# A change to a kernel

A Trainium2 kernel in Tile. Each change is traced through the code before it is run; then its result is given, and at the end why.

## The inputs

From the reference program:

~~~python
D_MODEL = 1024
BATCH = 1
SEQ = 256
DEPTH = 2
N_A_LAYERS = DEPTH // 2
N_B_LAYERS = DEPTH - N_A_LAYERS
DN_HEADS = 8
DN_HEAD_K = 128
DN_HEAD_V = 128
DN_CONV = 4
DN_CHUNK = 64
DN_KEY_WIDTH = DN_HEADS * DN_HEAD_K
DN_VAL_WIDTH = DN_HEADS * DN_HEAD_V
DN_QKV_WIDTH = 2 * DN_KEY_WIDTH + DN_VAL_WIDTH
DN_IN_WIDTH = DN_QKV_WIDTH + DN_VAL_WIDTH + 2 * DN_HEADS
NSA_HEADS = 16
NSA_KV_GROUPS = 4
NSA_HEAD_DIM = 64
NSA_REP = NSA_HEADS // NSA_KV_GROUPS
NSA_WIDTH = NSA_HEADS * NSA_HEAD_DIM
N_BRANCH = 3
CMP_BLOCK = 32
CMP_STRIDE = 16
CMP_HIDDEN = 128
SEL_BLOCK = 64
SEL_TOPK = 16
WINDOW = 512
Q_BLOCK = 128
FORCED_SCORE = 1.0e4
NSA_IN_WIDTH = NSA_WIDTH + N_BRANCH * NSA_WIDTH + N_BRANCH * NSA_HEADS
SHARED_KV_WIDTH = N_BRANCH * 2 * NSA_KV_GROUPS * NSA_HEAD_DIM
ROPE_THETA = 10000.0
NORM_EPS = 1e-6
DEEPNORM_ALPHA = (2.0 * DEPTH) ** 0.25
DEEPNORM_BETA = (8.0 * DEPTH) ** -0.25
kernel_name = 'yoco_gdn_nsa_deepnorm_hybrid'
~~~

The reference program's inputs, by name, type and shape:

~~~text
x: float32 [1, 256, 1024]
a_w_in: float32 [1, 1024, 4112]
a_conv_w: float32 [1, 4, 3072]
a_a_log: float32 [1, 8]
a_dt_bias: float32 [1, 8]
a_norm_w: float32 [1, 128]
a_w_out: float32 [1, 1024, 1024]
a_ln_w: float32 [1, 1024]
a_ln_b: float32 [1, 1024]
s_w_kv: float32 [1024, 1536]
s_pe_k: float32 [32, 64]
s_pe_v: float32 [32, 64]
s_w1_k: float32 [32, 64, 128]
s_w2_k: float32 [128, 64]
s_w1_v: float32 [32, 64, 128]
s_w2_v: float32 [128, 64]
b_w_in: float32 [1, 1024, 4144]
b_w_out: float32 [1, 1024, 1024]
b_ln_w: float32 [1, 1024]
b_ln_b: float32 [1, 1024]
~~~

## The kernel

This version passes the check below. Parts that the changes do not touch are left out, as marked.

~~~python
import math
from contextlib import ExitStack
import numpy as np
import concourse.bass as bass
import concourse.tile as tile
from concourse import mybir
from concourse._compat import with_exitstack
F32 = mybir.dt.float32
F32R = mybir.dt.float32r
BF16 = mybir.dt.bfloat16
AF = mybir.ActivationFunctionType
ALU = mybir.AluOpType
AX = mybir.AxisListType
PSUM = bass.MemoryType.PSUM
P = 128
T = 256
D = 1024
NH = 8
SQRT2 = float((2.0 * 2) ** 0.25)
EPS = 1e-6
UNIT = 129 * 128
NRAW, NSPL, AHEAD, NPOOL, NWARM = 3, 8, 4, 320, 10
UNITS = "001101101101101101011111"
FA = [1] * 26
FB = [1] * 26
NEG = -1e30
C_ID, C_TRI, C_SUF, C_M16, C_BLK, NCON_A = 0, 128, 256, 384, 512, 520
C_CM0, C_CM1, C_ROW, C_BD, C_ROPE, C_KC, NCON_B = 0, 272, 544, 548, 552, 1064, 1192
def make_consts():
    c = np.zeros((P, NCON_A), np.float32)
    p = np.arange(P)[:, None]
    f = np.arange(P)[None, :]
    c[:, C_ID:C_ID + P] = p == f
    c[:, C_TRI:C_TRI + P] = p <= f
    c[:, C_SUF:C_SUF + P] = p > f
    c[:, C_M16:C_M16 + P] = (p // 32 == f // 32) & (p % 32 < 16) & (f % 32 >= 16)
    c[:, C_BLK:C_BLK + 8] = p // 16 == np.arange(8)[None, :]
    ca = c
    c = np.zeros((P, NCON_B), np.float32)
    cm = np.where(f <= p, np.float32(0), np.float32(NEG))
    n = np.arange(16)[None, :]
    for off, t in ((C_CM0, p), (C_CM1, p + P)):
        c[:, off:off + P] = cm
        c[:, off + P:off + 2 * P] = cm
        c[:, off + 256:off + 272] = np.where((n < 15) & (16 * n + 31 <= t), np.float32(0), np.float32(NEG))
    c[:, C_ROW:C_ROW + 1] = p >= 31
    c[:32, C_BD:C_BD + 2] = p[:32] // 16 == np.arange(2)[None, :]
    half = 32
    inv = (10000.0 ** (-np.arange(half, dtype=np.float64) / half)).astype(np.float32)
    def tab(pos):
        ang = pos.astype(np.float32)[:, None] * inv[None, :]
        co, si = np.cos(ang).astype(np.float32), np.sin(ang).astype(np.float32)
        return np.concatenate([co, co], 1), np.concatenate([-si, si], 1)
    for t in range(2):
        co, si = tab(np.arange(P) + t * P)
        s = np.float32(64 ** -0.5)
        for i, a in enumerate((co * s, si * s, co, si)):
            o = C_ROPE + (t * 4 + i) * 64
            c[:, o:o + 64] = a
    co, si = tab(np.minimum(np.arange(16) * 16 + 31, 255))
    for i, a in enumerate((co, si)):
        a = np.concatenate([a.T, a.T], 0)
        c[:, C_KC + i * 64:C_KC + (i + 1) * 64] = np.tile(a, (1, 4))
    return ca, c
@with_exitstack
def trunk(ctx: ExitStack, tc: tile.TileContext, I: dict, out: bass.AP, dbg=None):
    nc = tc.nc
    V, S, G, PE = nc.vector, nc.scalar, nc.gpsimd, nc.tensor
    cp = ctx.enter_context(tc.tile_pool(name="cp", bufs=1))
    ring = ctx.enter_context(tc.tile_pool(name="ring", bufs=4))
    xp_ = ctx.enter_context(tc.tile_pool(name="xp", bufs=1))
    sm = ctx.enter_context(tc.tile_pool(name="sm", bufs=2))
    dr = ctx.enter_context(tc.tile_pool(name="dr", bufs=1, space=bass.MemoryType.DRAM))
    ph = ExitStack()
    pj = ph.enter_context(tc.tile_pool(name="pj", bufs=3, space=PSUM))
    pg = ph.enter_context(tc.tile_pool(name="pg", bufs=5, space=PSUM))
    b8 = ph.enter_context(tc.tile_pool(name="b8", bufs=7))
    b4 = ph.enter_context(tc.tile_pool(name="b4", bufs=3))
    wk = ph.enter_context(tc.tile_pool(name="wk", bufs=3))
    def big(name, shape, dt=F32):
        return b8.tile(shape, dt, tag="b8", name=name)
    def xtile(tag, name, dt=F32R, shape=(P, 8, T)):
        return xp_.tile(list(shape), dt, tag=tag, name=name)
    def bank(name):
        return pg.tile([P, 512], F32, tag="pg", name=name)
    def pjb(name):
        return pj.tile([P, 512], F32, tag="pj", name=name)
    def dump(name, ap):
        if dbg is not None and name in dbg:
            nc.sync.dma_start(dbg[name], ap)
    order = ([("wqkv", i) for i in range(24)] + [("wz", i) for i in range(8)] +
             [("wo", i) for i in range(8)] + [("skv", i) for i in range(4, 12)] +
             [("skv", i) for i in range(0, 4)] + [("bq", i) for i in range(4)] +
             [("w1", i) for i in range(4)] + [("bq", i) for i in range(4, 8)] +
             [("bz", i) for i in range(24)] + [("bo", i) for i in range(8)])
    index = {k: i for i, k in enumerate(order)}
    raws, splits = {}, {}
    state = {"l": 0, "s": 0}
    def load_to(n):
        while state["l"] < min(n, len(order)):
            k = order[state["l"]]
            t = ring.tile([P, 1024], F32, tag="raw", name=f"raw_{k[0]}_{k[1]}", bufs=NRAW)
            nc.sync.dma_start(t, I[k[0]][k[1]])
            raws[k] = t
            state["l"] += 1
    def split_to(n):
        while state["s"] < min(n, len(order)):
# ... lines 108 to 113 left out
            h = ring.tile([P, 1024], F32R, tag="whi", name=f"hi_{k[0]}_{k[1]}", bufs=NSPL)
            l = ring.tile([P, 1024], F32R, tag="wlo", name=f"lo_{k[0]}_{k[1]}", bufs=NSPL)
# ... lines 116 to 118 left out
            splits[k] = (h, l)
    def get(k):
        split_to(index[k] + AHEAD)
        return raws[k] if k[0] == "w1" else splits[k]
    def fm_part(ps, k, half, ah, al_):
        wh, wl = get(k)
        wh = wh.rearrange("p (k f) -> p k f", k=8)
        wl = wl.rearrange("p (k f) -> p k f", k=8)
        for kt in range(4 * half, 4 * half + 4):
            PE.matmul(ps[:, 0:T], wh[:, kt, :], ah[:, kt, :], start=kt == 0, stop=False)
            PE.matmul(ps[:, 0:T], wh[:, kt, :], al_[:, kt, :], start=False, stop=False)
            PE.matmul(ps[:, 0:T], wl[:, kt, :], ah[:, kt, :], start=False, stop=kt == 7)
    def proj_fm(k, ah, al_, name):
        ps = pjb(name)
        for half in range(2):
            fm_part(ps, k, half, ah, al_)
        return ps
    def tm_part(ps, k, part, t, ah, al_):
        wh, wl = get(k)
        wh = wh.rearrange("p (k f) -> p k f", k=2)
        wl = wl.rearrange("p (k f) -> p k f", k=2)
        tt = slice(t * P, (t + 1) * P)
        for k4 in range(2):
            kt = part * 2 + k4
            PE.matmul(ps, ah[:, kt, tt], wh[:, k4, :], start=kt == 0, stop=False)
            PE.matmul(ps, al_[:, kt, tt], wh[:, k4, :], start=False, stop=False)
            PE.matmul(ps, ah[:, kt, tt], wl[:, k4, :], start=False, stop=kt == 7)
    fills = []
    def fill(n):
        for _ in range(n):
            while fills and fills.pop(0)():
                pass
    def add_tm(w, c, ts_, ah, al_, done):
        pst = {}
        def unit(part, t):
            if part == 0:
                pst[t] = pjb(f"p{w}{c}{t}")
            tm_part(pst[t], (w, 4 * c + part), part, t, ah, al_)
            if part == 3:
                done(c, t, pst[t])
        for part in range(4):
            for t in ts_:
                fills.append(lambda part=part, t=t: unit(part, t))
    xT = xtile("x1", "xT", F32)
    wba = cp.tile([P, 8, 16], F32, name="wba")
# ... lines 164 to 167 left out
    al = cp.tile([P, 2, NH], F32, name="al")
    nc.scalar.dma_start(al, I["al"].partition_broadcast(P))
    con = cp.tile([P, NCON_A], F32, name="con")
    nc.gpsimd.dma_start(con, I["ca"])
    cw = cp.tile([P, 24, 4], F32, name="cw")
    nc.gpsimd.dma_start(cw, I["cw"])
    load_to(2)
    nw = cp.tile([P, 1], F32, name="nw")
# ... lines 176 to 178 left out
    ones = cp.tile([P, 1], F32, name="ones")
    V.memset(ones, 1.0)
    mhalf = cp.tile([P, 16], F32, name="mhalf")
    G.memset(mhalf, -0.5)
    phalf = cp.tile([P, 16], F32, name="phalf")
    G.memset(phalf, 0.5)
    xh = xtile("xh", "xh")
    xl = xtile("xl", "xl")
    for q in range(4):
        c = slice(2 * q, 2 * q + 2)
        S.copy(xh[:, c, :], xT[:, c, :])
        V.tensor_tensor(xl[:, c, :], xT[:, c, :], xh[:, c, :].bitcast(F32), op=ALU.subtract)
    gps = bank("gps")
    warm = wk.tile([P, 512], BF16, tag="dg", name="warm", bufs=2)
# ... lines 193 to 199 left out
    ba = wk.tile([16, T], F32, tag="sq", name="ba", bufs=2)
# ... lines 201 to 204 left out
    ea = cp.tile([P, NH], F32, name="ea")
    S.activation(ea, al[:, 0, :], AF.Exp)
    beta = cp.tile([P, 2, NH], F32, name="beta")
# ... lines 208 to 210 left out
    s_ = cp.tile([P, 2, NH], F32, name="s_")
    V.tensor_tensor(s_, lg[:, :, 1, :], al[:, 1:2, :].to_broadcast([P, 2, NH]), op=ALU.add)
    na = cp.tile([P, 2, NH], F32, name="na")
    V.tensor_scalar(na, s_, -1.0, None, op0=ALU.mult)
    V.tensor_tensor(na, na, s_, op=ALU.min)
    e_ = cp.tile([P, 2, NH], F32, name="e_")
    S.activation(e_, na, AF.Exp)
    y_ = cp.tile([P, 2, NH], F32, name="y_")
# ... lines 219 to 221 left out
    y2 = cp.tile([P, 2, NH], F32, name="y2")
    V.tensor_tensor(y2, y_, y_, op=ALU.mult)
    po = cp.tile([P, 2, NH], F32, name="po")
# ... lines 225 to 230 left out
    g = cp.tile([P, 2, NH], F32, name="g")
# ... lines 232 to 236 left out
    gc = cp.tile([P, 24], F32, name="gc")
    def decay():
        PE.matmul(cps[:, 0:16], tri, g.rearrange("p t h -> p (t h)"), start=True, stop=True)
        PE.matmul(cps[:, 16:24], con[:, C_SUF:C_SUF + P], g[:, 0, :], start=True, stop=True)
        V.tensor_copy(gc, cps[:, 0:24])
        for q in range(2):
            hs = slice(4 * q, 4 * q + 4)
            rows = [bank(f"gr{q}{t}") for t in range(2)]
            for t in range(2):
                for h in range(4):
                    u = t * NH + 4 * q + h
                    PE.transpose(rows[t][:, h * P:(h + 1) * P], gc[:, u:u + 1].to_broadcast([P, P]), ident)
            r3 = [r.rearrange("p (h i) -> p h i", h=4) for r in rows]
            def col(o):
                return gc[:, o + 4 * q:o + 4 * q + 4, None].to_broadcast([P, 4, P])
            V.tensor_tensor(E1[:, hs, 0:P], r3[0], col(0), op=ALU.subtract)
            V.tensor_tensor(E1[:, hs, P:T], r3[1], col(16), op=ALU.add)
            V.tensor_tensor(E2[:, hs, :], r3[1], col(8), op=ALU.subtract)
            for e in (E1[:, hs, 0:P], E2[:, hs, :]):
                G.affine_select(e, e, pattern=[[0, 4], [1, P]], base=0, channel_multiplier=-1,
                                compare_op=ALU.is_ge, fill=NEG)
        for q in range(2):
            hs = slice(4 * q, 4 * q + 4)
            S.activation(E1[:, hs, :], E1[:, hs, :], AF.Exp)
            S.activation(E2[:, hs, :], E2[:, hs, :], AF.Exp)
    E1 = big("E1", [P, NH, T])
    E2 = b4.tile([P, NH, P], F32, tag="b4", name="E2")
    def conv_silu(ps, hd, dst=None):
        y = wk.tile([P, T], F32, tag="cv", name=f"cv{hd}", bufs=6)
        xs = wk.tile([P, T], F32, tag="xs", name=f"xs{hd}", bufs=3)
        S.copy(xs, ps[:, 0:T])
        S.activation(y, ps[:, 0:T], AF.Copy, scale=cw[:, hd, 3:4])
        for i in (2, 1, 0):
            s = 3 - i
            V.scalar_tensor_tensor(y[:, s:], xs[:, 0:T - s], cw[:, hd, i:i + 1], y[:, s:],
                                   op0=ALU.mult, op1=ALU.add)
        S.activation(y if dst is None else dst, y, AF.Silu)
        return y
    kf = big("kf", [P, NH, T])
    MT1 = big("MT1", [P, NH, T])
    MT2 = b4.tile([P, NH, P], F32, tag="b4", name="MT2")
    AT1, AT2 = E1, E2
    ssk = cp.tile([P, NH, 2], F32, name="ssk")
    sb = cp.tile([P, NH, 2], F32, name="sb")
    nk = cp.tile([P, NH, 2], F32, name="nk")
    scrM = dr.tile([2 * NH * UNIT], F32, name="scrM")
    scrX = dr.tile([2, P, 256], F32, name="scrX")
    def diag_ap(t):
        return bass.AP(tensor=t.tensor, offset=t.offset, ap=[[16 * 128 + 16, 128], [128, 16], [1, 16]])
    def post_k(h):
        kk = bank(f"kk{h}")
        PE.matmul(kk[:, 0:T], kf[:, h, 0:P], kf[:, h, :], start=True, stop=True)
        PE.matmul(kk[:, T:T + P], kf[:, h, P:T], kf[:, h, P:T], start=True, stop=True)
        for t in range(2):
            dg = wk.tile([P, P], F32, tag="dg", name=f"dg{h}{t}", bufs=2)
            V.tensor_tensor_reduce(out=dg, in0=kk[:, t * T:t * T + P], in1=ident, scale=1.0, scalar=0.0,
                                   op0=ALU.mult, op1=ALU.add, accum_out=ssk[:, h, t:t + 1])
        V.tensor_scalar_add(ssk[:, h, :], ssk[:, h, :], EPS)
        G.tensor_tensor(nk[:, h, :], ssk[:, h, :], phalf[:, 0:2], op=ALU.pow)
        V.reciprocal(sb[:, h, :], ssk[:, h, :])
        V.tensor_tensor(sb[:, h, :], sb[:, h, :], beta[:, :, h], op=ALU.mult)
        V.scalar_tensor_tensor(MT1[:, h, :], kk[:, 0:T], sb[:, h, 0:1], E1[:, h, :], op0=ALU.mult, op1=ALU.mult)
        V.scalar_tensor_tensor(MT2[:, h, :], kk[:, T:T + P], sb[:, h, 1:2], E2[:, h, :],
                               op0=ALU.mult, op1=ALU.mult)
        if h % 4 == 3:
            for t in range(2):
                src = MT1[:, h - 3:h + 1, 0:P] if t == 0 else MT2[:, h - 3:h + 1, :]
                d = bass.AP(tensor=scrM.tensor, offset=scrM.offset + (t * NH + h - 3) * UNIT,
                            ap=[[128, 128], [UNIT, 4], [1, 128]])
                nc.gpsimd.dma_start(d, src)
    Vt = big("Vt", [P, 2, NH, P])
    vfs = {}
    def post_v(h):
        vt = bank(f"vt{h}")
        for t in range(2):
            PE.transpose(vt[:, t * P:(t + 1) * P], vfs[h][:, t * P:(t + 1) * P], ident)
        for t in range(2):
            S.activation(Vt[:, t, h, :], vt[:, t * P:(t + 1) * P], AF.Copy, scale=nk[:, h, t:t + 1])
    for h in range(NH):
        ps = proj_fm(("wqkv", 2 * h), xh, xl, f"pv{h}")
        if h == 0:
            decay()
        else:
            post_k(h - 1)
        vfs[h] = conv_silu(ps, 2 * NH + h)
        ps = proj_fm(("wqkv", 2 * h + 1), xh, xl, f"pk{h}")
        if h:
            post_v(h - 1)
        conv_silu(ps, h, kf[:, h, :])
    ya = wk.tile([P, 2, 16, 16], F32, tag="Y", name="ya", bufs=4)
    yb = wk.tile([P, 2, 16, 16], F32, tag="Y", name="yb", bufs=4)
    Bd, Xs, XsT, fs_ = ya[:, 0], ya[:, 1], yb[:, 0], yb[:, 1]
    G.memset(Xs, 0.0)
    for r in range(16):
        G.memset(Xs[:, r, r:r + 1], 1.0)
    Xc = wk.tile([P, 2, 16, 16], F32, tag="Y", name="Xc", bufs=4)
    X = [None, None]
    blk = con[:, C_BLK:C_BLK + 8]
    m16 = con[:, C_M16:C_M16 + P][:, None, :].to_broadcast([P, NH, P])
    Ms, Ys = [None, None], {}
    lo, hi = slice(0, 64), slice(64, 128)
    def inv_substitute():
        nc.gpsimd.dma_start(Bd, diag_ap(scrM))
        for r in range(15):
            n = 15 - r
            tm = fs_
            V.tensor_tensor(tm[:, 0:n, 0:r + 1], Bd[:, r, r + 1:16].unsqueeze(2).to_broadcast([P, n, r + 1]),
                            Xs[:, r:r + 1, 0:r + 1].to_broadcast([P, n, r + 1]), op=ALU.mult)
            V.tensor_tensor(Xs[:, r + 1:16, 0:r + 1], Xs[:, r + 1:16, 0:r + 1], tm[:, 0:n, 0:r + 1],
                            op=ALU.subtract)
        V.tensor_copy(XsT, Xs.rearrange("p a b -> p b a"))
        nc.gpsimd.dma_start(scrX[0], Xs.rearrange("p a b -> p (a b)"))
        nc.gpsimd.dma_start(scrX[1], XsT.rearrange("p a b -> p (a b)"))
        for m in range(2):
            nc.gpsimd.dma_start(Xc[:, m], bass.AP(tensor=scrX.tensor, offset=scrX.offset + m * P * 256,
                                                  ap=[[16, 128], [2048, 16], [1, 16]]))
    def inv_expand(t):
        X[t] = big(f"X{t}", [P, 2, NH, P])
        for m in range(2):
            xo = X[t][:, m].rearrange("p u (b i) -> p u b i", b=8)
            V.tensor_tensor(xo, Xc[:, m, t * 8:(t + 1) * 8, None, :].to_broadcast([P, 8, 8, 16]),
                            blk[:, None, :, None].to_broadcast([P, 8, 8, 16]), op=ALU.mult)
        Ms[t] = b4.tile([P, NH, P], F32, tag="b4", name=f"Ms{t}")
        G.tensor_tensor(Ms[t], MT1[:, :, 0:P] if t == 0 else MT2, m16, op=ALU.mult)
    def inv_y16(t, q):
        yp = bank(f"yp{t}{q}")
        for h in range(4):
            PE.matmul(yp[:, h * P:(h + 1) * P], Ms[t][:, 4 * q + h, :], X[t][:, 0, 4 * q + h, :],
                      start=True, stop=True)
        Ys[t, q] = wk.tile([P, 4, P], F32, tag="Y", name=f"Y{t}{q}", bufs=4)
        S.copy(Ys[t, q].rearrange("p a b -> p (a b)"), yp)
    def inv_x16(t, q):
        Y = Ys[t, q]
        x1p = bank(f"x1p{t}{q}")
        x2p = bank(f"x2p{t}{q}")
        for h in range(4):
            PE.matmul(x1p[:, h * P:(h + 1) * P], X[t][:, 1, 4 * q + h, :], Y[:, h, :], start=True, stop=True)
            PE.matmul(x2p[:, h * P:(h + 1) * P], Y[:, h, :], X[t][:, 1, 4 * q + h, :], start=True, stop=True)
        for m, pp in ((0, x1p), (1, x2p)):
            xx = X[t][:, m, 4 * q:4 * q + 4, :].rearrange("p a b -> p (a b)")
            V.tensor_tensor(xx, xx, pp, op=ALU.subtract)
    def inv_y32(t):
        yp = bank(f"y32{t}")
        for h in range(NH):
            for b in range(2):
                l_, h_ = slice(64 * b, 64 * b + 32), slice(64 * b + 32, 64 * b + 64)
                M_ = MT1[l_, h, h_] if t == 0 else MT2[l_, h, h_]
                PE.matmul(yp[h_, h * 32:(h + 1) * 32], M_, X[t][l_, 0, h, l_], start=True, stop=True)
        Ys[t, 2] = wk.tile([P, NH, 32], F32, tag="Y", name=f"Y32{t}", bufs=4)
        for b in range(2):
            h_ = slice(64 * b + 32, 64 * b + 64)
            S.copy(Ys[t, 2][h_].rearrange("p a b -> p (a b)"), yp[h_, 0:256])
    def inv_x32(t):
        Y = Ys[t, 2]
        xp = bank(f"x32{t}")
        for h in range(NH):
            for b in range(2):
                l_, h_ = slice(64 * b, 64 * b + 32), slice(64 * b + 32, 64 * b + 64)
                PE.matmul(xp[h_, h * 32:(h + 1) * 32], X[t][h_, 1, h, h_], Y[h_, h, :], start=True, stop=True)
                PE.matmul(xp[l_, h * 32:(h + 1) * 32], Y[h_, h, :], X[t][h_, 1, h, h_], start=True, stop=True)
        for b in range(2):
            l_, h_ = slice(64 * b, 64 * b + 32), slice(64 * b + 32, 64 * b + 64)
            S.mul(X[t][h_, 0, :, l_], xp[h_, 0:256].rearrange("p (a b) -> p a b", a=8), -1.0)
            V.tensor_scalar(X[t][l_, 1, :, h_], xp[l_, 0:256].rearrange("p (a b) -> p a b", a=8), -1.0, None,
                            op0=ALU.mult)
    def inv_y64(t):
        yp = bank(f"y64{t}")
        for h in range(NH):
            M_ = MT1[lo, h, hi] if t == 0 else MT2[lo, h, hi]
            PE.matmul(yp[hi, h * 64:(h + 1) * 64], M_, X[t][lo, 0, h, lo], start=True, stop=True)
        Ys[t, 3] = wk.tile([P, NH, 64], F32, tag="Y", name=f"Y64{t}", bufs=4)
        S.copy(Ys[t, 3][hi].rearrange("p a b -> p (a b)"), yp[hi, :])
    def inv_x64(t):
        xp = bank(f"x64{t}")
        for h in range(NH):
            PE.matmul(xp[lo, h * 64:(h + 1) * 64], Ys[t, 3][hi, h, :], X[t][hi, 1, h, hi], start=True, stop=True)
        V.tensor_scalar(X[t][lo, 1, :, hi], xp[lo, :].rearrange("p (a b) -> p a b", a=8), -1.0, None, op0=ALU.mult)
    sqp = cps
    qfs = {}
    def post_q(h):
        qf = qfs[h]
        sq = wk.tile([P, T], F32, tag="sq", name=f"sq{h}", bufs=2)
        S.activation(sq, qf, AF.Square)
        qk = bank(f"qk{h}")
        PE.matmul(qk[:, 0:T], kf[:, h, 0:P], qf, start=True, stop=True)
        PE.matmul(qk[:, T:T + P], kf[:, h, P:T], qf[:, P:T], start=True, stop=True)
        for t in range(2):
            PE.matmul(sqp[:, 32 + t * 8 + h:33 + t * 8 + h], sq[:, t * P:(t + 1) * P], ones, start=True, stop=True)
        V.scalar_tensor_tensor(AT1[:, h, :], qk[:, 0:T], sb[:, h, 0:1], E1[:, h, :], op0=ALU.mult, op1=ALU.mult)
        V.scalar_tensor_tensor(AT2[:, h, :], qk[:, T:T + P], sb[:, h, 1:2], E2[:, h, :],
                               op0=ALU.mult, op1=ALU.mult)
    steps = {2: [lambda: inv_expand(0)], 3: [lambda: inv_expand(1), lambda: inv_y16(0, 0)],
             4: [lambda: inv_y16(0, 1), lambda: inv_x16(0, 0), lambda: inv_y16(1, 0)],
             5: [lambda: inv_x16(0, 1), lambda: inv_y16(1, 1), lambda: inv_x16(1, 0)],
             6: [lambda: inv_y32(0), lambda: inv_x16(1, 1), lambda: inv_x32(0)],
             7: [lambda: inv_y32(1), lambda: inv_y64(0), lambda: inv_x32(1)]}
    for h in range(NH):
        ps = proj_fm(("wqkv", 16 + h), xh, xl, f"pq{h}")
        if h == 0:
            post_k(NH - 1)
            inv_substitute()
        else:
            post_q(h - 1)
        if h == 1:
            post_v(NH - 1)
        qfs[h] = conv_silu(ps, NH + h)
        for f in steps.get(h, ()):
            f()
    dump("MT1", MT1)
    zs = xtile("x1", "zs", F32, (P, 2, D))
    def z_done(c, t, ps):
        S.activation(zs[:, t, c * 512:(c + 1) * 512], ps, AF.Silu)
    for c in range(2):
        add_tm("wz", c, (0, 1), xh, xl, z_done)
    lnp = {}
    def load_ln(nm, t):
        lnp[nm] = t
        nc.gpsimd.dma_start(t, I[nm].partition_broadcast(P))
    Z1 = Vt
    ops = {}
    def s_z1(q):
        zp = bank(f"z1p{q}")
        for h in range(4):
            PE.matmul(zp[:, h * P:(h + 1) * P], X[0][:, 1, 4 * q + h, :], Vt[:, 0, 4 * q + h, :],
                      start=True, stop=True)
        S.copy(Z1[:, 0, 4 * q:4 * q + 4, :].rearrange("p a b -> p (a b)"), zp)
    def s_lp(q):
        lp = bank(f"lp{q}")
        for h in range(4):
            PE.matmul(lp[:, h * P:(h + 1) * P], MT1[:, 4 * q + h, P:T], Z1[:, 0, 4 * q + h, :], start=True, stop=True)
        v2 = Vt[:, 1, 4 * q:4 * q + 4, :].rearrange("p a b -> p (a b)")
        V.tensor_tensor(v2, v2, lp, op=ALU.subtract)
    def s_z2(q):
        zp = bank(f"z2p{q}")
        for h in range(4):
            PE.matmul(zp[:, h * P:(h + 1) * P], X[1][:, 1, 4 * q + h, :], Vt[:, 1, 4 * q + h, :],
                      start=True, stop=True)
        S.copy(Z1[:, 1, 4 * q:4 * q + 4, :].rearrange("p a b -> p (a b)"), zp)
    def s_o1(q):
        op = ops[0, q] = bank(f"o1{q}")
        for h in range(4):
            PE.matmul(op[:, h * P:(h + 1) * P], AT1[:, 4 * q + h, 0:P], Z1[:, 0, 4 * q + h, :], start=True, stop=True)
    def s_o2(q):
        op = ops[1, q] = bank(f"o2{q}")
        for h in range(4):
            c = slice(h * P, (h + 1) * P)
            PE.matmul(op[:, c], AT1[:, 4 * q + h, P:T], Z1[:, 0, 4 * q + h, :], start=True, stop=False)
            PE.matmul(op[:, c], AT2[:, 4 * q + h, :], Z1[:, 1, 4 * q + h, :], start=False, stop=True)
    rr, ogs = {}, {}
    epsq = cp.tile([P, 2, NH], F32, name="epsq")
    def rms(t, q):
        sq = wk.tile([P, 4, P], F32, tag="Y", name=f"osq{t}{q}", bufs=4)
        S.activation(sq.rearrange("p a b -> p (a b)"), ops[t, q], AF.Square)
        ms = sm.tile([P, 4], F32, tag="ms", name=f"ms{t}{q}")
        V.tensor_reduce(ms, sq, axis=AX.X, op=ALU.add)
        V.scalar_tensor_tensor(ms, ms, 1.0 / 128, epsq[:, t, 4 * q:4 * q + 4], op0=ALU.mult, op1=ALU.add)
        rr[t, q] = sm.tile([P, 4], F32, tag="r", name=f"r{t}{q}", bufs=4)
        G.tensor_tensor(rr[t, q], ms, mhalf[:, 0:4], op=ALU.pow)
    def gate(t, q):
        og = ogs[t, q] = wk.tile([P, 4, P], F32, tag="Y", name=f"og{t}{q}", bufs=4)
        for h in range(4):
            c = (4 * q + h) * P
            V.scalar_tensor_tensor(og[:, h, :], ops[t, q][:, h * P:(h + 1) * P], rr[t, q][:, h:h + 1],
                                   zs[:, t, c:c + P], op0=ALU.mult, op1=ALU.mult)
    def out_t(t, q):
        tp = bank(f"otp{t}{q}")
        for h in range(4):
            PE.transpose(tp[:, h * P:(h + 1) * P], ogs[t, q][:, h, :], ident)
        oh = oTh[:, 4 * q:4 * q + 4, t * P:(t + 1) * P]
        tp3 = tp.rearrange("p (a b) -> p a b", a=4)
        S.activation(oh, tp3, AF.Copy, scale=nw)
        V.scalar_tensor_tensor(oTl[:, 4 * q:4 * q + 4, t * P:(t + 1) * P], tp3, nw, oh.bitcast(F32),
                               op0=ALU.mult, op1=ALU.subtract)
    fill(1)
    post_q(NH - 1)
    V.tensor_scalar(epsq, sqp[:, 32:48].rearrange("p (t h) -> p t h", t=2), EPS, EPS * 128,
                    op0=ALU.add, op1=ALU.mult)
    inv_x64(0)
    inv_y64(1)
    fill(1)
    s_z1(0)
    s_z1(1)
    inv_x64(1)
    fill(1)
    s_lp(0)
    s_lp(1)
    s_o1(0)
    fill(2)
    s_z2(0)
    s_z2(1)
    rms(0, 0)
    fill(2)
    s_o2(0)
    rms(1, 0)
    fill(2)
    gate(0, 0)
    gate(1, 0)
    s_o1(1)
    rms(0, 1)
    fill(2)
    oTh = big("oTh", [P, 8, T], F32R)
    oTl = big("oTl", [P, 8, T], F32R)
    out_t(0, 0)
    s_o2(1)
    rms(1, 1)
    fill(2)
    out_t(1, 0)
    fill(4)
    xt_ = big("xtok", [P, 2, D])
    nc.scalar.dma_start(xt_, I["xtok"])
    lna = big("lna", [P, 2, D])
    load_ln("alw", lna[:, 0, :])
    load_ln("alb", lna[:, 1, :])
    gate(0, 1)
    gate(1, 1)
    dump("Z", Z1)
    def residual_ln(pst, xin, t, w, b, dst):
        st = sm.tile([P, 2, 6], F32, tag="st", name=f"st_{w}{t}")
        for c in range(2):
            cc = slice(c * 512, (c + 1) * 512)
            V.scalar_tensor_tensor(dst[:, cc], xin[:, cc], SQRT2, pst[c], op0=ALU.mult, op1=ALU.add)
            V.bn_stats(st[:, c, :], dst[:, cc])
        mv = sm.tile([P, 2], F32, tag="mv", name=f"mv_{w}{t}")
        V.bn_aggr(mv, st.rearrange("p a b -> p (a b)"))
        V.tensor_scalar_add(mv[:, 1:2], mv[:, 1:2], EPS)
        G.tensor_tensor(mv[:, 1:2], mv[:, 1:2], mhalf[:, 0:1], op=ALU.pow)
        for c in range(2):
            cc = slice(c * 512, (c + 1) * 512)
            V.scalar_tensor_tensor(dst[:, cc], dst[:, cc], mv[:, 0:1], lnp[w][:, cc], op0=ALU.subtract, op1=ALU.mult)
            V.scalar_tensor_tensor(dst[:, cc], dst[:, cc], mv[:, 1:2], lnp[b][:, cc], op0=ALU.mult, op1=ALU.add)
    def transpose_split(src, t, q, dh, dl, nb):
        tp = nb(f"tp_{dh.name}{t}{q}")
        for h in range(4):
            PE.transpose(tp[:, h * P:(h + 1) * P], src(4 * q + h), ident)
        tp3 = tp[:, 0:512].rearrange("p (a b) -> p a b", a=4)
        oh = dh[:, 4 * q:4 * q + 4, t * P:(t + 1) * P]
        S.copy(oh, tp3)
        V.tensor_tensor(dl[:, 4 * q:4 * q + 4, t * P:(t + 1) * P], tp3, oh.bitcast(F32), op=ALU.subtract)
    x1 = xtile("x1", "x1", F32, (P, 2, D))
    x1h = xtile("xh", "x1h")
    x1l = xtile("xl", "x1l")
    po_ = {}
    def o_done(c, t, ps):
        po_[t, c] = ps
        if c == 1:
            residual_ln([po_[t, 0], po_[t, 1]], xt_[:, t, :], t, "alw", "alb", x1[:, t, :])
# ... lines 583 to 590 left out
    for q in range(2):
        transpose_split(lambda k: x1[:, 0, k * P:(k + 1) * P], 0, q, x1h, x1l, bank)
    dump("x1", x1)
    ph.close()
    ph = ctx.enter_context(ExitStack())
    pj = ph.enter_context(tc.tile_pool(name="pjb", bufs=2, space=PSUM))
    ps_ = ph.enter_context(tc.tile_pool(name="ps", bufs=2, space=PSUM))
    pt_ = ph.enter_context(tc.tile_pool(name="pt", bufs=1, space=PSUM))
    b8 = ph.enter_context(tc.tile_pool(name="b8b", bufs=2))
    wk = ph.enter_context(tc.tile_pool(name="wkb", bufs=2))
    cb = wk.tile([P, NCON_B], F32, name="cb", bufs=1)
    nc.gpsimd.dma_start(cb, I["cb"])
    w2 = wk.tile([P, 320], F32, name="w2", bufs=1)
    nc.gpsimd.dma_start(w2, I["w2"])
    wg = wk.tile([P, 8, P], F32, tag="zz0", name="wg", bufs=1)
    G.memset(wg[:, :, 48:P], 0.0)
    nc.gpsimd.dma_start(wg[:, :, 0:48], I["bg"])
    def sbank(name):
        return ps_.tile([P, 2, 512], F32, tag="s", name=name)
    def tbank(name):
        return pt_.tile([P, 512], F32, tag="t", name=name)
    def obank(name):
        return pt_.tile([P, 512], F32, tag="o", name=name)
    def rope(src, n, t, which, name):
# ... lines 615 to 617 left out
        A = wk.tile([P, n, 64], F32, tag="ra", name=f"ra{name}", bufs=6)
        B = wk.tile([P, n, 64], F32, tag="ra", name=f"rb{name}", bufs=6)
# ... lines 620 to 624 left out
        for q in range(n // 4):
            HL = wk.tile([P, 4, 2, 64], F32R, tag="hl", name=f"hl{name}{q}", bufs=3)
# ... lines 627 to 631 left out
    kh = wk.tile([P, 4, 528], F32R, name="kh", bufs=1)
    kl = wk.tile([P, 4, 528], F32R, name="kl", bufs=1)
    vt_ = wk.tile([P, 2, 2, 4, 65], F32, name="vtok", bufs=1)
# ... lines 635 to 638 left out
    def kv_done(c, t, ps):
        kind = c - 1
        S.copy(vt_[:, kind, t, :, 0:64], ps[:, 256:512].rearrange("p (a d) -> p a d", d=64))
        HL, = rope(ps[:, 0:256], 4, t, 2, f"k{kind}{t}")
        kq.append((kind, t, HL))
    def k_post():
        kind, t, HL = kq.pop(0)
        tp = tbank(f"ktp{kind}{t}")
        for g_ in range(4):
            PE.transpose(tp[:, g_ * P:(g_ + 1) * P], HL[:, g_, :], ident)
        tp3 = tp.rearrange("p (a b) -> p a b", a=4)
        c0 = t * 272 + kind * P
        c = slice(c0, c0 + P)
        S.copy(kh[0:64, :, c], tp3[0:64])
        V.tensor_copy(kh[64:128, :, c], tp3[0:64])
        S.copy(kl[0:64, :, c], tp3[64:128])
        V.tensor_copy(kl[64:128, :, c], tp3[64:128])
# ... lines 656 to 659 left out
    for q in range(2):
        transpose_split(lambda k: x1[:, 1, k * P:(k + 1) * P], 1, q, x1h, x1l, tbank if q else obank)
    k_post()
    fill(4)
# ... lines 664 to 667 left out
    C2 = wk.tile([P, 2, 8, 5, 16], F32, tag="zz3", name="C2", bufs=1)
    G.memset(C2[:, :, :, 4, :], 0.0)
    for a, nm in enumerate(("pek", "pev")):
        pe_ = sm.tile([P, 16], F32, tag="pe", name=nm)
# ... lines 672 to 674 left out
    for a in range(2):
        for gp in range(2):
            ps = proj_fm(("skv", 2 * a + gp), x1h, x1l, f"pc{a}{gp}")
            pv = ps[:, 0:T].rearrange("p (n m c) -> p m n c", n=16, m=8, c=2)
            for g2 in range(2):
                src = pv[64 * g2:64 * g2 + 64]
                S.copy(C2[0:64, a, :, 2 * gp + g2, :], src[:, :, :, 0])
                V.tensor_copy(C2[64:128, a, :, 2 * gp + g2, :], src[:, :, :, 1])
            if kq:
                k_post()
    hid = wk.tile([P, 2, 4, 16], F32, name="hid", bufs=1)
    G.memset(hid, 0.0)
    vbd = wk.tile([32, 4, 2, 65], F32, name="vbd", bufs=1)
    bd = cb[0:32, C_BD:C_BD + 2]
    def compress(a):
        w1 = [get(("w1", 2 * a + n0)).rearrange("p (m h) -> p m h", m=8) for n0 in range(2)]
        hp = tbank(f"hp{a}") if a else obank(f"hp{a}")
        for m in range(16):
            n0 = m // 8
            PE.matmul(hp[:, 0:75], w1[n0][:, m % 8, :], C2[:, a, m % 8, :, n0:n0 + 15], start=m == 0, stop=m == 15)
        hb = sm.tile([P, 1], F32, tag="hb", name=f"hb{a}")
        V.tensor_copy(hb, hp[:, 60:61])
        S.activation(hid[:, a, :, 0:15], hp[:, 0:60].rearrange("p (g n) -> p g n", g=4), AF.Silu, bias=hb)
    def compressed_k():
# ... lines 699 to 702 left out
        kc = sm.tile([P, 64], F32, tag="kc", name="kc")
        kc2 = sm.tile([P, 64], F32, tag="kc2", name="kc2")
# ... lines 705 to 710 left out
    def compressed_v():
        vcp = tbank("vcp")
        for g_ in range(4):
            hr = sm.tile([P, 2, 16], F32, tag="hr", name=f"hr{g_}")
            G.tensor_copy(hr, hid[:, 1, g_:g_ + 1, :].to_broadcast([P, 2, 16]))
            PE.matmul(vcp[0:32, g_ * 64:(g_ + 1) * 64], hr.rearrange("p a b -> p (a b)"), w2[:, 256:320],
                      start=True, stop=True)
        for g_ in range(4):
            V.tensor_tensor(vbd[:, g_, :, 0:64], vcp[0:32, None, g_ * 64:(g_ + 1) * 64].to_broadcast([32, 2, 64]),
                            bd[:, :, None].to_broadcast([32, 2, 64]), op=ALU.mult)
        G.tensor_copy(vbd[:, :, :, 64], bd[:, None, :].to_broadcast([32, 4, 2]))
    qT = [b8.tile([P, 8, T], F32R, tag="b8", name=f"qT{i}") for i in range(2)]
    qq = []
    def q_done(c, t, ps):
        for q, HL in enumerate(rope(ps, 8, t, 0, f"q{c}{t}")):
            qq.append((c, t, q, HL))
    def q_post():
        c, t, q, HL = qq.pop(0)
        tp = tbank(f"qtp{c}{t}{q}")
        for h in range(4):
            PE.transpose(tp[:, h * P:(h + 1) * P], HL[:, h, :], ident)
        S.copy(qT[c][:, 4 * q:4 * q + 4, t * P:(t + 1) * P], tp.rearrange("p (a b) -> p a b", a=4))
    zz = {}
    def bz_done(c, t, ps):
        i = 2 * t + c // 3
        if i not in zz:
            zz[i] = wk.tile([P, 1536], F32, tag=f"zz{i}", name=f"zz{i}", bufs=1)
        zdone.add((c, t))
        th = wk.tile([P, 512], F32, tag="ra", name=f"th{c}{t}", bufs=6)
        S.activation(th, ps, AF.Tanh, scale=0.5)
        V.scalar_tensor_tensor(zz[i][:, (c % 3) * 512:(c % 3 + 1) * 512], th, 1.0, ps, op0=ALU.add, op1=ALU.mult)
    def zview(t, c0, n):
        i, o = c0 // 1536, c0 % 1536
        return zz[2 * t + i][:, o:o + n]
# ... lines 745 to 768 left out
    def need_z(t, cols):
        while not all((c, t) in zdone for c in range(-(-cols // 512))):
            fill(1)
# ... lines 772 to 774 left out
    wgh = wk.tile([P, 8, P], F32R, tag="zz2", name="wgh", bufs=1)
    wgl = wk.tile([P, 8, P], F32R, tag="zz1", name="wgl", bufs=1)
    S.copy(wgh, wg)
    V.tensor_tensor(wgl, wg, wgh.bitcast(F32), op=ALU.subtract)
    gt = cp.tile([P, 2, 48], F32, name="gt")
# ... lines 780 to 784 left out
    gf = sm.tile([48, T], F32, tag="gf", name="gf", bufs=1)
# ... lines 786 to 797 left out
    order1 = [(1, h) for h in range(16)]
    units = [order0.pop(0) if k == "0" else order1.pop(0) for k in UNITS]
    S_, PT_, PTT, PC, PCT = {}, {}, {}, {}, {}
    cnt = {"n": 0}
    def scores(u):
        t, h = u
        sp = S_[u] = sbank(f"s{t}{h}")
        for j in range(2):
            hh = h + j if t == 0 else h
            lq = qT[hh // 8][:, hh % 8, t * P:(t + 1) * P]
            n = 272 if t == 0 or j == 0 else 256
            c0 = 272 if t == 1 and j == 1 else 0
            for i, kk in enumerate((kh, kl)):
                PE.matmul(sp[:, j, 0:n], lq, kk[:, hh // 4, c0:c0 + n], start=i == 0, stop=i == 1)
    def softmax(u):
        t, h = u
        sp = S_[u]
        cm = cb[:, C_CM0:C_CM0 + 272] if t == 0 else cb[:, C_CM1:C_CM1 + 272]
        if t == 0:
            V.tensor_tensor(sp[:, :, 0:272], sp[:, :, 0:272], cm[:, None, :].to_broadcast([P, 2, 272]), op=ALU.add)
        else:
            V.tensor_tensor(sp[:, 1, 0:256], sp[:, 1, 0:256], cm[:, 0:256], op=ALU.add)
            V.tensor_tensor(sp[:, 0, 256:272], sp[:, 0, 256:272], cm[:, 256:272], op=ALU.add)
        mx = sm.tile([P, 6], F32, tag="mx", name=f"mx{t}{h}", bufs=4)
        pt = PT_[u] = wk.tile([P, 2, 2, P], F32, tag="hl", name=f"pt{t}{h}", bufs=3)
        if t == 0 or h % 2 == 0:
            PC[t, h] = wk.tile([P, 2, 16], F32, tag="Pc", name=f"Pc{t}{h}", bufs=4)
        Pc = PC[t, h - h % 2]
        s4 = sp[:, :, 0:256].rearrange("p j (b k) -> p j b k", b=2)
        if t == 0:
            V.tensor_reduce(mx[:, 0:4].rearrange("p (j b) -> p j b", j=2), s4, axis=AX.X, op=ALU.max, negate=True)
            V.tensor_reduce(mx[:, 4:6], sp[:, :, 256:272], axis=AX.X, op=ALU.max, negate=True)
            for j in range(2):
                for b in range(2):
                    S.activation(pt[:, j, b, :], s4[:, j, b, :], AF.Exp, bias=mx[:, 2 * j + b:2 * j + b + 1])
                S.activation(Pc[:, j, :], sp[:, j, 256:272], AF.Exp, bias=mx[:, 4 + j:5 + j])
        else:
            V.tensor_reduce(mx[:, 0:2], s4.rearrange("p j b k -> p b j k"), axis=AX.XY, op=ALU.max, negate=True)
            V.tensor_reduce(mx[:, 4:5], sp[:, 0, 256:272], axis=AX.X, op=ALU.max, negate=True)
# ... lines 837 to 839 left out
    def transposes(u):
# ... lines 841 to 846 left out
        PT = PTT[u] = wk.tile([P, 2, 2, P], F32, tag="ra", name=f"PT{t}{h}", bufs=6)
        (S.copy if cnt["n"] % 2 else V.tensor_copy)(PT.rearrange("p a b c -> p (a b c)"), tp)
        cnt["n"] += 1
        if t == 0 or h % 2:
# ... lines 851 to 853 left out
            PCT[t, h] = wk.tile([32, P], F32, tag="PcT", name=f"PcT{t}{h}", bufs=2)
            S.copy(PCT[t, h], c)
    def readout(t, h):
# ... lines 857 to 860 left out
        for r in range(2):
            PT = PTT[0, h] if t == 0 else PTT[1, h + r]
            for b in range(2):
                if t == 0:
                    PE.matmul(o3[:, r, 1 + b, :], PT[:, r, b, :], vt_[:, b, 0, g_, :], start=True, stop=True)
                else:
                    for j in range(2):
                        PE.matmul(o3[:, r, 1 + b, :], PT[:, j, b, :], vt_[:, b, j, g_, :], start=j == 0, stop=j == 1)
        PE.matmul(o3[:, :, 0, :], PCT[t, h], vbd[:, g_, :, :], start=True, stop=True)
        rc = sm.tile([P, 2, 3], F32, tag="rc", name=f"rc{t}{h}")
        V.reciprocal(rc, o3[:, :, :, 64])
        V.tensor_tensor(rc, rc, gt[:, t, h * 3:h * 3 + 6].rearrange("p (r b) -> p r b", b=3), op=ALU.mult)
        W = wk.tile([P, 2, 3, 64], F32, tag="W", name=f"W{t}{h}", bufs=2)
# ... lines 874 to 882 left out
    def merge(t, k0, n, nb):
        tp = nb(f"tp_b{t}{k0}")
        for k in range(n):
            PE.transpose(tp[:, k * P:(k + 1) * P], zview(t, (k0 + k) * 384, 128), ident)
        tp3 = tp[:, 0:n * P].rearrange("p (a b) -> p a b", a=n)
        oh = bT[0][:, k0:k0 + n, t * P:(t + 1) * P]
        S.copy(oh, tp3)
        V.tensor_tensor(bT[1][:, k0:k0 + n, t * P:(t + 1) * P], tp3, oh.bitcast(F32), op=ALU.subtract)
        return True
    def bo_unit(t, c, part):
        if part == 0:
            pb_[t, c] = pjb(f"pbo{c}{t}")
        tm_part(pb_[t, c], ("bo", 4 * c + part), part, t, *bT)
        if part == 3 and c == 1:
            residual_ln([pb_[t, 0], pb_[t, 1]], x1[:, t, :], t, "blw", "blb", x1[:, t, :])
            nc.sync.dma_start(out[t * P:(t + 1) * P, :], x1[:, t, :])
    def add_bo(t, pairs):
        for c, part in pairs:
            fills.append(lambda c=c, part=part: bo_unit(t, c, part))
    ready = []
    def advance():
        if cnt["t0"] == 8:
            cnt["t0"] = 0
            cnt["bo"] = 1
            while fills:
                fill(1)
            bT.extend((xtile("xh", "bTh"), xtile("xl", "bTl")))
            split_to(len(order))
            for nm in ("blw", "blb"):
                load_ln(nm, ring.tile([P, D], F32, tag="raw", name=nm, bufs=NRAW))
            fills.append(lambda: merge(0, 0, 4, tbank))
            fills.append(lambda: merge(0, 4, 4, obank))
            add_bo(0, [(c, part) for c in range(2) for part in range(4)])
        while cnt["bo"] and ready:
            g_ = ready.pop(0)
            fills.insert(min(1, len(fills)), lambda g_=g_: merge(1, 2 * g_, 2, obank))
            add_bo(1, [(0, g_), (1, g_)])
    cnt.update(t0=0, bo=0)
    n = len(units)
    for i in range(n + 2):
        fill(FA[i])
        if i < n:
            scores(units[i])
        fill(FB[i])
        if 1 <= i <= n:
            transposes(units[i - 1])
        if i < n:
            softmax(units[i])
        if i >= 2:
            t, h = units[i - 2]
            if t == 0 or h % 2:
                readout(t, h - h % 2)
                if t == 0:
                    cnt["t0"] += 1
                elif h % 4 == 3:
                    ready.append(h // 4)
                advance()
    while fills:
        fill(1)
def _fm(w, cols, n):
    a = w[:, cols].reshape(8, P, n, P)
    return np.ascontiguousarray(a.transpose(2, 1, 0, 3)).reshape(n, P, 1024)
def _tm(w, cols, n):
    a = w[:, cols].reshape(4, 2, P, n, 512)
    return np.ascontiguousarray(a.transpose(3, 0, 2, 1, 4)).reshape(4 * n, P, 1024)
def layout(inp):
    A = {k: np.asarray(v) for k, v in inp.items()}
    x = A["x"][0]
    w = A["a_w_in"][0]
    r = np.arange
    o = {}
    o["xT"] = x.T.reshape(8, P, T).transpose(1, 0, 2)
    o["xtok"] = x.reshape(2, P, D).transpose(1, 0, 2)
    vk = [r(b + P * h, b + P * h + P) for h in range(NH) for b in (2048, 1024)]
    o["wqkv"] = _fm(w, np.concatenate(vk + [r(1024)]), 24)
    o["wz"] = _tm(w, r(3072, 4096), 2)
    o["wba"] = w[:, 4096:4112].reshape(8, P, 16).transpose(1, 0, 2)
    cw = A["a_conv_w"][0].reshape(4, 24, P)
    cw = cw[:, np.concatenate([r(8, 16), r(0, 8), r(16, 24)])]
    o["cw"] = cw.transpose(2, 1, 0)
    o["al"] = np.stack([A["a_a_log"][0], A["a_dt_bias"][0]])
    o["nw"] = A["a_norm_w"][0].reshape(P, 1)
    o["wo"] = _tm(A["a_w_out"][0], r(1024), 2)
    o["alw"], o["alb"] = A["a_ln_w"][0], A["a_ln_b"][0]
    o["blw"], o["blb"] = A["b_ln_w"][0], A["b_ln_b"][0]
    kv = A["s_w_kv"]
    o["skv"] = np.concatenate([_fm(kv, r(512), 4), _tm(kv, r(512, 1536), 2)])
    o["w1"] = np.concatenate([A[k].reshape(2, 8, 2, 64, 128).transpose(0, 2, 3, 1, 4).reshape(2, P, 1024)
                              for k in ("s_w1_k", "s_w1_v")])
    for k in ("k", "v"):
        o["pe" + k] = A["s_pe_" + k].reshape(16, 2, 64).transpose(1, 2, 0).reshape(P, 16)
    w2 = A["s_w2_k"]
    sw = np.concatenate([w2[:, 32:], w2[:, :32]], 1)
    o["w2"] = np.concatenate([w2, w2, sw, sw, A["s_w2_v"]], 1)
    b = A["b_w_in"][0]
    o["bq"] = _tm(b, r(1024), 2)
    zc = 1024 + r(3072).reshape(3, 16, 64).transpose(1, 0, 2).reshape(-1)
    o["bz"] = _tm(b, zc, 6)
    gcols = 4096 + r(48).reshape(3, 16).T.reshape(-1)
    o["bg"] = b[:, gcols].reshape(8, P, 48).transpose(1, 0, 2)
    o["bo"] = _tm(A["b_w_out"][0], r(1024), 2)
    o["ca"], o["cb"] = make_consts()
    return {k: np.ascontiguousarray(v) for k, v in o.items()}
def kernel(**inputs):
    import concourse.bacc as _bacc
    import concourse.tile as _tile
    from concourse.bass_utils import run_bass_kernel_spmd as _run
    nc = _bacc.Bacc("TRN2", target_bir_lowering=False, num_devices=1)
    arrays, aps = {}, {}
    for name, a in layout(inputs).items():
        arrays[f"in_{name}"] = a
        aps[name] = nc.dram_tensor(f"in_{name}", a.shape, mybir.dt.from_np(a.dtype), kind="ExternalInput").ap()
    out = nc.dram_tensor("out_0", (T, D), F32, kind="ExternalOutput").ap()
    with _tile.TileContext(nc, schedule_with_timeline_sim=True) as tc:
        trunk(tc, aps, out)
    r = _run(nc, [arrays], core_ids=[0])
    return np.asarray(r.results[0]["out_0"]).reshape(1, T, D)
~~~

## The check

Each version is built for the chip and then run in the instruction-level simulator with its race detector on. The run must end, and the outputs must be finite and agree with the reference within bounds. A version can fail by a data race, a semaphore race, a deadlock, NaN or inf, wrong values, a read of memory that it has not written, or a refusal by the build. The simulator fills memory that was never written with NaN and refuses most reads of bytes that still belong to an earlier tile. Tile gives a tile its slot at its first write; tiles of one tag take their slots in the order in which the code first writes them, while other ready work may be reordered; a deadlock over slots is found when the kernel is built.

## Change 1, to the kernel above

~~~diff
--- before.py
+++ after.py
@@ -20,6 +20,16 @@
 EPS = 1e-6
 UNIT = 129 * 128
 NRAW, NSPL, AHEAD, NPOOL, NWARM = 3, 8, 4, 320, 10
+LAG = 2
+HEADS = ([("v", 0), ("v", 1)] + [("k", h) for h in range(8)] + [("v", h) for h in range(2, 8)] +
+         [("q", h) for h in range(8)])
+STEPS = {11: ["inv_load()"], 13: ["inv_rows(0, 4)"], 14: ["inv_rows(4, 8)"], 15: ["inv_rows(8, 12)"],
+         16: ["inv_rows(12, 15)", "inv_store()"], 18: ["inv_expand(0)"],
+         19: ["inv_expand(1)", "inv_y16(0, 0)"],
+         20: ["inv_y16(0, 1)", "inv_x16(0, 0)", "inv_y16(1, 0)"],
+         21: ["inv_x16(0, 1)", "inv_y16(1, 1)", "inv_x16(1, 0)"],
+         22: ["inv_y32(0)", "inv_x16(1, 1)", "inv_x32(0)"],
+         23: ["inv_y32(1)", "inv_y64(0)", "inv_x32(1)"]}
 UNITS = "001101101101101101011111"
 FA = [1] * 26
 FB = [1] * 26
@@ -312,17 +322,6 @@
             PE.transpose(vt[:, t * P:(t + 1) * P], vfs[h][:, t * P:(t + 1) * P], ident)
         for t in range(2):
             S.activation(Vt[:, t, h, :], vt[:, t * P:(t + 1) * P], AF.Copy, scale=nk[:, h, t:t + 1])
-    for h in range(NH):
-        ps = proj_fm(("wqkv", 2 * h), xh, xl, f"pv{h}")
-        if h == 0:
-            decay()
-        else:
-            post_k(h - 1)
-        vfs[h] = conv_silu(ps, 2 * NH + h)
-        ps = proj_fm(("wqkv", 2 * h + 1), xh, xl, f"pk{h}")
-        if h:
-            post_v(h - 1)
-        conv_silu(ps, h, kf[:, h, :])
     ya = wk.tile([P, 2, 16, 16], F32, tag="Y", name="ya", bufs=4)
     yb = wk.tile([P, 2, 16, 16], F32, tag="Y", name="yb", bufs=4)
     Bd, Xs, XsT, fs_ = ya[:, 0], ya[:, 1], yb[:, 0], yb[:, 1]
@@ -335,15 +334,17 @@
     m16 = con[:, C_M16:C_M16 + P][:, None, :].to_broadcast([P, NH, P])
     Ms, Ys = [None, None], {}
     lo, hi = slice(0, 64), slice(64, 128)
-    def inv_substitute():
+    def inv_load():
         nc.gpsimd.dma_start(Bd, diag_ap(scrM))
-        for r in range(15):
+    def inv_rows(r0, r1):
+        for r in range(r0, r1):
             n = 15 - r
             tm = fs_
             V.tensor_tensor(tm[:, 0:n, 0:r + 1], Bd[:, r, r + 1:16].unsqueeze(2).to_broadcast([P, n, r + 1]),
                             Xs[:, r:r + 1, 0:r + 1].to_broadcast([P, n, r + 1]), op=ALU.mult)
             V.tensor_tensor(Xs[:, r + 1:16, 0:r + 1], Xs[:, r + 1:16, 0:r + 1], tm[:, 0:n, 0:r + 1],
                             op=ALU.subtract)
+    def inv_store():
         V.tensor_copy(XsT, Xs.rearrange("p a b -> p b a"))
         nc.gpsimd.dma_start(scrX[0], Xs.rearrange("p a b -> p (a b)"))
         nc.gpsimd.dma_start(scrX[1], XsT.rearrange("p a b -> p (a b)"))
@@ -430,18 +431,19 @@
              5: [lambda: inv_x16(0, 1), lambda: inv_y16(1, 1), lambda: inv_x16(1, 0)],
              6: [lambda: inv_y32(0), lambda: inv_x16(1, 1), lambda: inv_x32(0)],
              7: [lambda: inv_y32(1), lambda: inv_y64(0), lambda: inv_x32(1)]}
-    for h in range(NH):
-        ps = proj_fm(("wqkv", 16 + h), xh, xl, f"pq{h}")
-        if h == 0:
-            post_k(NH - 1)
-            inv_substitute()
-        else:
-            post_q(h - 1)
-        if h == 1:
-            post_v(NH - 1)
-        qfs[h] = conv_silu(ps, NH + h)
-        for f in steps.get(h, ()):
-            f()
+    post = {"v": post_v, "k": post_k, "q": post_q}
+    convs = {"v": lambda h, ps: vfs.__setitem__(h, conv_silu(ps, 2 * NH + h)),
+             "k": lambda h, ps: conv_silu(ps, h, kf[:, h, :]),
+             "q": lambda h, ps: qfs.__setitem__(h, conv_silu(ps, NH + h))}
+    for i, (m, h) in enumerate(HEADS):
+        ps = proj_fm(("wqkv", i), xh, xl, f"p{m}{h}")
+        if i == 1:
+            decay()
+        if i >= LAG:
+            post[HEADS[i - LAG][0]](HEADS[i - LAG][1])
+        convs[m](h, ps)
+        for f in STEPS.get(i, ()):
+            eval(f)
     dump("MT1", MT1)
     zs = xtile("x1", "zs", F32, (P, 2, D))
     def z_done(c, t, ps):
@@ -507,6 +509,7 @@
         S.activation(oh, tp3, AF.Copy, scale=nw)
         V.scalar_tensor_tensor(oTl[:, 4 * q:4 * q + 4, t * P:(t + 1) * P], tp3, nw, oh.bitcast(F32),
                                op0=ALU.mult, op1=ALU.subtract)
+    post_q(NH - 2)
     fill(1)
     post_q(NH - 1)
     V.tensor_scalar(epsq, sqp[:, 32:48].rearrange("p (t h) -> p t h", t=2), EPS, EPS * 128,
@@ -953,8 +956,8 @@
     o = {}
     o["xT"] = x.T.reshape(8, P, T).transpose(1, 0, 2)
     o["xtok"] = x.reshape(2, P, D).transpose(1, 0, 2)
-    vk = [r(b + P * h, b + P * h + P) for h in range(NH) for b in (2048, 1024)]
-    o["wqkv"] = _fm(w, np.concatenate(vk + [r(1024)]), 24)
+    first = {"q": 0, "k": 1024, "v": 2048}
+    o["wqkv"] = _fm(w, np.concatenate([r(first[m] + P * h, first[m] + P * h + P) for m, h in HEADS]), 24)
     o["wz"] = _tm(w, r(3072, 4096), 2)
     o["wba"] = w[:, 4096:4112].reshape(8, P, 16).transpose(1, 0, 2)
     cw = A["a_conv_w"][0].reshape(4, 24, P)
~~~

### Trace

1. The hunks in order.
- Constants: adds `LAG = 2`, the 24-entry list `HEADS`, and `STEPS`, a dict of strings keyed by projection index.
- First loop: the v/k interleaved loop over `NH` is removed, with its `decay()`, `post_k(h - 1)` and `post_v(h - 1)` calls.
- Inversion: `inv_substitute` becomes `inv_load`, `inv_rows(r0, r1)` and `inv_store` (tag "Y" tiles, `scrM`, `scrX`).
- Second loop: one loop over `HEADS` with `post`, `convs` and `eval(f)`; it touches "pj", "pg", "cv", `Vt`, `nk`, `sb`, `MT1`, `MT2`, `AT1`, `AT2`.
- Tail: `post_q(NH - 2)` is added before `fill(1)`.
- Layout: the columns of `wqkv` now follow `HEADS`.

2. Length and weight order. `HEADS` has 2 + 8 + 6 + 8 = 24 entries, the same as the 24 `wqkv` entries in `order`. The layout concatenates `first[m] + P * h` for the same list, with q at 0, k at 1024 and v at 2048. The old list used 2048 for v, 1024 for k and `r(1024)` for q. So tile i holds the weights of `HEADS[i]`. The `get` sequence is still 0 to 23, which leaves the rings "raw", "whi" and "wlo" in the same order. The conv index is `2 * NH + h` for v, `h` for k and `NH + h` for q, as before.

3. Does `eval(f)` find its names? The call stands directly in the body of `trunk`, not in a comprehension or lambda, so its locals include `inv_load`, `inv_rows`, `inv_store` and the other inner functions. All are defined above the loop. The old `steps` dict of lambdas is never called. Names resolve.

4. The first trips of the loop.
- i=0: ("v", 0). Projection, no post, then `conv_silu` fills `vfs[0]`.
- i=1: ("v", 1). Projection, `decay()`, `vfs[1]`.
- i=2: ("k", 0). Projection, then `post[HEADS[0][0]](HEADS[0][1])`, which is `post_v(0)`, then the conv into `kf[:, 0, :]`.
- i=3: ("k", 1). `post_v(1)`, then the conv into `kf[:, 1, :]`.
- i=4: ("k", 2). `post_k(0)`.
- i=5: ("k", 3). `post_k(1)`.

5. What does `post_v(0)` read at i=2? It transposes `vfs[0]`, written at i=0, with `ident`. It then issues `S.activation(Vt[:, t, h, :], vt[:, t * P:(t + 1) * P], AF.Copy, scale=nk[:, h, t:t + 1])`. The scale is a [P, 1] operand from `nk[:, 0, 0:1]` and then `nk[:, 0, 1:2]`.

6. Who writes `nk[:, 0, :]`? The tile is made by `nk = cp.tile([P, NH, 2], F32, name="nk")`. The only printed write is in `post_k`: `G.tensor_tensor(nk[:, h, :], ssk[:, h, :], phalf[:, 0:2], op=ALU.pow)`. For h = 0 that runs at i=4, two trips later in program order. No line is left out between the creation of `nk` and the loop, and nothing there sets it. `decay()` at i=1 writes `gc`, `E1` and `E2` only.

7. Could dependency tracking move the write ahead of the read? Dependencies come from the access history in trace order. The read comes first, so the later write at i=4 can only become a write that waits for that read. The write also needs `ssk[:, 0, :]`, which needs `kk0`, which needs `kf[:, 0, :]`, written after `post_v(0)`. No ordering supplies the value to the earlier activation.

8. The removed loop shows the dependency that went with it. There, trip h ran `post_k(h - 1)` before `post_v(h - 1)`, so `nk[:, h - 1, :]` existed. In the new list k7 is posted at i=11 and v2 at i=12, so `post_v(2)` to `post_v(7)` find their `nk`. Heads 0 and 1 do not: `post_v(1)` at i=3 reads `nk[:, 1, :]`, written at i=5. The fault is thus exactly two heads and four activations, and `nk` as a whole tile has not even had a first write, hence no slot, at the first of them.

9. Remaining places: the inversion. `post_k(7)` runs at i=11, since `HEADS[9]` is ("k", 7), and its `h % 4 == 3` branch stores the last part of `scrM`. `inv_load()` follows in the same trip, so the read of `scrM` comes after every write in trace order. The row ranges 0-4, 4-8, 8-12 and 12-15 cover r = 0 to 14, as `range(15)` did, and `inv_store()` follows the last. `inv_expand(0)` at i=18 comes after the `Xc` load at i=16.

10. Slots of "cv" and "Y". Six "cv" slots hold `vfs` or `qfs` for two trips plus the current tile, at most three live. Tag "Y" has four slots: `ya`, `yb`, `Xc`, then `Y00` at i=19. `Y01` at i=20 needs the slot of `ya`, last read by the transposing copy and store at i=16. No cycle is seen.

11. Does `Ms1` jam on tag "b4" (three slots: `E2`, `MT2`, `Ms0`)? Its first write at i=19 waits for `inv_y16(0, 1)` at i=20, the last reader of `Ms0`. That reader needs `Ms0`, `X[0]` and a bank, none of which comes from behind the stalled write in the GpSimd queue. `post_q(1)` and `post_q(2)` use no GpSimd op. It resolves.

12. The end of the loop. i=23 posts `HEADS[21]`, which is q5. `post_q(NH - 2)` is q6 and `post_q(NH - 1)` is q7, both before `epsq` reads `sqp[:, 32:48]`. All eight q heads are posted once.

13. Weighing. The one fault is the read of `nk` for heads 0 and 1 before any write, certain on every schedule and met early. The simulator's fill would be NaN there, so NaN in `Vt` would follow if the read were allowed. The expected first report is the read of unwritten memory, with a NaN finding or a builder refusal of an unwritten tile as less likely labels for the same fault.

Verdict before the run: it reads memory that it has not written, or goes out of bounds (chance of passing: 2 in 100).

### Result

The version read memory that it had not written, or went out of bounds.

~~~text
RuntimeError: Attempt to read data for sbuf tensor nk_202 (id: 44) accessed memory that's uninitialized
~~~

## Trying a fix

Steps 5 to 8 found this fault: `nk_202` is the tile `nk`, and the first `HEADS` line sets the early read off. The repair must post k0 and k1 before v0 and v1; reordering `HEADS` also reorders the weights and keeps the lag uniform.

~~~diff
--- before.py
+++ after.py
@@ -22,5 +22,5 @@
 NRAW, NSPL, AHEAD, NPOOL, NWARM = 3, 8, 4, 320, 10
 LAG = 2
-HEADS = ([("v", 0), ("v", 1)] + [("k", h) for h in range(8)] + [("v", h) for h in range(2, 8)] +
+HEADS = ([("k", 0), ("k", 1), ("v", 0), ("v", 1)] + [("k", h) for h in range(2, 8)] + [("v", h) for h in range(2, 8)] +
          [("q", h) for h in range(8)])
 STEPS = {11: ["inv_load()"], 13: ["inv_rows(0, 4)"], 14: ["inv_rows(4, 8)"], 15: ["inv_rows(8, 12)"],
~~~

Posts now run k0, k1, v0, v1 at i=2 to i=5, so `nk` is written before either reader, and `decay()` at i=1 still precedes `post_k(0)`. The list keeps 24 entries and k7 stays at index 9, so `STEPS` stays valid. Each v tile in "cv" lives two trips, well inside six slots. The remaining risk is a fault hidden in the moved inversion, such as a slot deadlock or a race; the slot orders there look sound. Chance of passing: 87 in 100.

The patched version passed the check.

The pass confirms the order k0, k1, v0, v1 under this check; no chip ran it. The patch cures the fault, since both `nk` writes now come before their readers in program order. It gives up the change's two leading v projections and brings `post_k(0)`, which reads `E1`, to the trip right after `decay()`. The call site, with a longer lag for v0 and v1 alone, was another place to mend.

## Why change 1 failed

The rule is the check's own: most reads of bytes never written are refused, this one among them, and a write that comes later in program order cannot supply them. The message does not name the reading instruction; the first activation of `post_v(0)` is likely.

By the code a chip would be harmed too (not run): ScalarE would scale the V rows of heads 0 and 1 by leftover SBUF bytes, and no later line recomputes them from the right scale. In the first kernel `post_k(h - 1)` preceded `post_v(h - 1)` for each head, which protected the same activation.

The trace in hindsight. The verdict before the run was right, by the real cause. Steps 4 to 6 decided it. Step 7 rightly closed the hope that dependency tracking would bring the later write forward. One clause is loose: step 6 says that `decay()` writes `gc`, `E1` and `E2` only, but it also writes `cps` and the `gr` banks in PSUM; it does not write `nk`, so the conclusion holds. The recount gives four early activations, k7 posted at i=11, v2 at i=12 and q5 at i=23, all as traced. The result settles the label left open in step 13: the simulator stopped at the read itself, not at a NaN or in the build. The trace named no second fault. The pass of the patched version agrees with its closures on weight order, `scrM`, "Y" and "b4". The deciding steps rested on no left-out line.

To carry over. When a loop is reordered and its post-processing is delayed by a fixed lag, list for each delayed call the place in program order that writes every value it reads, above all for entries moved to the front. A lag that covers the item's own projection need not cover a value produced by another item's post step.
